# A change to a kernel

A Trainium2 kernel in raw Bass. Each change is traced through the code before it is run; then its result is given, and at the end why.

## The inputs

From the reference program:

~~~python
D_MODEL = 1024
BATCH = 1
SEQ = 512
DEPTH = 1
HEAD_DIM = 64
NORM_EPS = 1e-6
RWKV_HEADS = 8
RWKV_WIDTH = RWKV_HEADS * HEAD_DIM
LORA_DECAY = 64
LORA_AAA = 64
LORA_GATE = 128
RWKV_COLS = 3 * RWKV_WIDTH + LORA_DECAY + LORA_AAA + LORA_GATE
RWKV_SPLITS = (RWKV_WIDTH, 2 * RWKV_WIDTH, 3 * RWKV_WIDTH,
               3 * RWKV_WIDTH + LORA_DECAY, 3 * RWKV_WIDTH + LORA_DECAY + LORA_AAA)
RWKV_GN_EPS = 64e-5
CONV_WIDTH = 512
CONV_K = 3
CONV_COLS = 3 * CONV_WIDTH
ATTN_GROUPS = ((128, 1), (512, 4), (2048, 16))
HEADS_PER_GROUP = 4
ATTN_HEADS = HEADS_PER_GROUP * len(ATTN_GROUPS)
ATTN_WIDTH = ATTN_HEADS * HEAD_DIM
ATTN_COLS = 3 * ATTN_WIDTH
ATTN_OUT_WIDTH = HEADS_PER_GROUP * HEAD_DIM
ALIBI_MAX_EXP = 8.0
N_BRANCH = 3
GATE_COLS = N_BRANCH * D_MODEL
IN_COLS = RWKV_COLS + CONV_COLS + ATTN_COLS + GATE_COLS
IN_SPLITS = (RWKV_COLS, RWKV_COLS + CONV_COLS, RWKV_COLS + CONV_COLS + ATTN_COLS)
D_FF = ((8 * D_MODEL + 767) // 768) * 256
~~~

The reference program's inputs, by name, type and shape:

~~~text
x: float32 [1, 512, 1024]
norm_mix_pre: float32 [1, 1024]
norm_mix_post: float32 [1, 1024]
norm_ffn_pre: float32 [1, 1024]
norm_ffn_post: float32 [1, 1024]
w_in: float32 [1, 1024, 8704]
rwkv_mu: float32 [1, 1792]
rwkv_w0: float32 [1, 512]
rwkv_w_up: float32 [1, 64, 512]
rwkv_a0: float32 [1, 512]
rwkv_a_up: float32 [1, 64, 512]
rwkv_g_up: float32 [1, 128, 512]
rwkv_k_k: float32 [1, 512]
rwkv_k_a: float32 [1, 512]
rwkv_r_k: float32 [1, 8, 64]
rwkv_ln_w: float32 [1, 512]
rwkv_ln_b: float32 [1, 512]
conv_w: float32 [1, 3, 512]
w_branch: float32 [1, 1280, 1024]
w_out: float32 [1, 1024, 1024]
w_ffn_in: float32 [1, 1024, 5632]
w_ffn_out: float32 [1, 2816, 1024]
~~~

## The kernel

This version passes the check below. Parts that the changes do not touch are left out, as marked.

~~~python
import math
from contextlib import ExitStack
import concourse.bass as bass
from concourse import mybir
def hybrid_layer(nc, x, norm_mix_post, norm_ffn_pre, norm_ffn_post, w_in, rwkv_w_up, rwkv_a_up, rwkv_g_up,
                 rwkv_ln_w, rwkv_ln_b, w_branch, w_out, w_ffn_in, w_ffn_out, x_t, channel_params, out, spill):
    F = mybir.dt.float32
    R = mybir.dt.float32r
    I32 = mybir.dt.int32
    ALU = mybir.AluOpType
    ACT = mybir.ActivationFunctionType
    AX = mybir.AxisListType.X
    P = 128
    SEQ, D = x.shape[1], x.shape[2]
    NT = SEQ // P
    KT = D // P
# ... lines 17 to 50 left out
    N_MERGE, N_OUT, N_FIN, N_FOUT = D // SC, KT // 2, FT, FT // 2
    S_ATT = N_WIN + 1
    S_MERGE = [N_WIN] + [S_ATT + g for g in range(1, N_MERGE)]
    S_OUT = N_WIN + N_MERGE + 1
    S_FIN = S_OUT + N_OUT
    N_PLAIN = 6
    N_MIX = N_FIN - N_PLAIN
    S_FOUT = S_FIN + N_PLAIN
# ... lines 59 to 75 left out
    with ExitStack() as ctx:
# ... lines 77 to 79 left out
        def fixed(name, shape, dt=F):
# ... lines 81 to 87 left out
        a_hi = fixed("a_hi", [P, KT, SEQ], R)
        a_lo = fixed("a_lo", [P, KT, SEQ], R)
# ... lines 90 to 93 left out
        head_rows = nc.alloc_sbuf_tensor_at("head_rows", [P, 2 * P], F, offset=top[0])
# ... lines 95 to 105 left out
        def arena(name, shape, offset, dt=F):
# ... lines 107 to 197 left out
        N_FORMS = 7
        A11, S1, A12, S2, RS, S3, A22 = range(N_FORMS)
# ... lines 200 to 207 left out
        squares, row_at = arena("squares", [P, D], AT_FORM(S3))
# ... lines 209 to 216 left out
        a_norm, _ = arena("a_norm", [P, KT, SEQ], 4 * SEQ * 6)
        s_raw, _ = arena("s_raw", [P, 4, KT // 2, HALF], 4 * SEQ * 14)
        f_gate = nc.alloc_sbuf_tensor_at("f_gate", [P, SEQ], F, offset=AT_RUN)
        f_sig = nc.alloc_sbuf_tensor_at("f_sig", [P, SEQ], F, offset=AT_RUN + 4 * SEQ)
        def turned_over(name, shape, offset, dt=F):
# ... lines 222 to 230 left out
        t12_raw = nc.alloc_sbuf_tensor_at("t12_raw", [P, 2 * BLK], F, offset=AT_RUN)
# ... lines 232 to 236 left out
        ps = ctx.enter_context(nc.psum_tensor("ps", [P, 8, SEQ], F))
# ... lines 238 to 242 left out
        def sem(name):
            return ctx.enter_context(nc.semaphore(name))
# ... lines 245 to 255 left out
        win_loaded, dil_loaded, conv_loaded = sem("win_loaded"), sem("dil_loaded"), sem("conv_loaded")
# ... lines 257 to 269 left out
        turned, h_hi_ready, h_lo_ready = sem("turned"), sem("h_hi_ready"), sem("h_lo_ready")
# ... lines 271 to 281 left out
        kk_ready, sq_ready, ssq_done, ssq_ready = Signal("kk_ready"), Signal("sq_ready"), Signal("ssq_done"), Signal("ssq_ready")
        norm_ready, ops_ready, g_ready, rk_ready = Signal("norm_ready"), Signal("ops_ready"), Signal("g_ready"), Signal("rk_ready")
        toks_done, toks_ready, bonus_done = Signal("toks_done"), Signal("toks_ready"), Signal("bonus_done")
        mt_done, mt_ready = Signal("mt_done", NH // 2), Signal("mt_ready", NH // 2)
        pairs_ready, halves_ready = Signal("pairs_ready"), Signal("halves_ready")
        excess_done, excess_turned = Signal("excess_done", LEVELS - 1), Signal("excess_turned", LEVELS - 2)
        cross_done, cross_ready = Signal("cross_done"), Signal("cross_ready")
        w_done, w_ready = Signal("w_done"), Signal("w_ready")
        x_done, x_ready = Signal("x_done", 2), Signal("x_ready", 2)
        u_done, u_ready = Signal("u_done", 2), Signal("u_ready", 2)
        s_done, s_ready = Signal("s_done", 2), Signal("s_ready", 2)
        y_done = Signal("y_done", 2)
        y_mid, y_sq, y_var = Signal("y_mid"), Signal("y_sq"), Signal("y_var")
        y_std, y_ready, y_turned, y_a_ready = Signal("y_std"), Signal("y_ready"), Signal("y_turned"), Signal("y_a_ready")
        state_zero = sem("state_zero")
        y_hi_ready, y_lo_ready = sem("y_hi_ready"), sem("y_lo_ready")
        att_tile_done = sem("att_tile_done")
        att_merged, pair_merged, merged_ready = sem("att_merged"), sem("pair_merged"), sem("merged_ready")
        branch_read = sem("branch_read")
        z_tile_done, z_root, x1_ready = sem("z_tile_done"), sem("z_root"), sem("x1_ready")
        f_gate_ready, f_read = sem("f_gate_ready"), sem("f_read")
        silu_sig, f_act_ready, f_hi_ready, f_lo_ready = sem("silu_sig"), sem("f_act_ready"), sem("f_hi_ready"), sem("f_lo_ready")
        row_ready = sem("row_ready")
        class Later:
            def __init__(self, earlier, used):
# ... lines 307 to 314 stand in the diff
        lo_group_landed = [sem(f"form_lo_landed_{i}") for i in range(len(lo_groups))]
        group_of = lambda f: [f in group for group in lo_groups].index(True)
        a_normed = after_turns(xm_ready)
        s_made = after_turns(lora_ready)
        form_hi_ready = after_turns(gate_ready)
        form_neg_ready = after_turns(z_done)
        b_hi_made = after_turns(g_done)
        b_lo_made = after_turns(z_ready)
        t1_made = after_turns(sig_ready)
        t2_made = after_turns(sums_run)
        t3_made = after_turns(exps_ready)
        t4_made = after_turns(kk_ready)
        t12_hi_made = after_turns(sq_ready)
        t12_lo_made = after_turns(ssq_done)
        t4_hi_made = after_turns(ssq_ready)
        t4_lo_made = after_turns(norm_ready)
        late_hi_made = after_turns(ops_ready)
        late_neg_made = after_turns(g_ready)
        late_lo_first = after_turns(rk_ready)
        p1_done = after_turns(toks_done)
        q5_done = after_turns(toks_ready)
        c11_done = after_turns(bonus_done)
        u2_done = after_turns(pairs_ready)
        c12_done = after_turns(halves_ready)
        u3_done = after_turns(cross_done)
# ... lines 340 to 411 left out
        K1, K2 = slice(0, KT // 2), slice(KT // 2, KT)
        a_block = {A11: a_norm[:, K1, EARLY], A12: a_norm[:, K2, EARLY], A22: a_norm[:, K2, LATE]}
        s_block = {S1: s_raw[:, 0], S2: s_raw[:, 1], S3: s_raw[:, 2], RS: s_raw[:, 3]}
        form_raw = lambda f: a_block[f] if f in a_block else s_block[f]
        FORM_ORDER = [A11, A12, A22, S1, S2, S3, RS]
# ... lines 417 to 435 left out
            def link(self, ins):
                self.k += 1
                ins.then_inc(self.sem, 1)
                self.eng.wait_ge(self.sem, self.turn * self.per + self.base + self.k)
# ... lines 440 to 447 left out
        def _(sp):
# ... lines 449 to 465 left out
            for i, (k0, k1) in enumerate(PIECES):
# ... lines 467 to 484 left out
            sp.dma_start(cols(CONV_T, 3 * CJ), sd[:, SPILL_CONV:SPILL_CONV + 3 * CJ]).then_inc(conv_loaded, 16)
# ... lines 486 to 510 left out
            sp.wait_ge(pv_done, N_PAIRS)
            sp.wait_ge(spilled[1 - last], SPILLED[1 - last])
            sp.wait_ge(spilled[last], SPILLED[last] - 16)
            sp.dma_start(g_att[:, 0:KT // 2], gate[2][:, 0:KT // 2]).then_inc(g_att_loaded[0], 16)
            sp.wait_ge(spilled[last], SPILLED[last])
            sp.dma_start(g_att[:, KT // 2:KT], gate[2][:, KT // 2:KT]).then_inc(g_att_loaded[1], 16)
            load_merge(1)
            sp.wait_ge(y_lo_ready, BT)
            load_gates(0)
            load_gates(1)
            for g in range(2, N_MERGE):
                load_merge(g)
                sp.wait_ge(pair_merged, g - 1)
                load_gates(g)
            for m in range(N_OUT):
                par.b = (S_OUT + m) % 2
                load(S_OUT + m, [(half2(par.b), wo[m])])
                if m == 0:
                    sp.wait_ge(slot_used, S_ATT + 1)
                    sp.dma_start(x_in[:], x[0].rearrange("(t p) d -> p t d", p=P)).then_inc(xin_loaded, 16)
                    sp.dma_start(gain_mix[:], norm_mix_post.broadcast_to((P, D))).then_inc(gains_loaded, 16)
                if m == 1:
                    sp.wait_ge(slot_used, S_OUT)
                    sp.wait_ge(pair_merged, N_MERGE)
                    sp.dma_start(gain_pre[:], norm_ffn_pre.broadcast_to((P, D))).then_inc(gains_loaded, 16)
            wf2 = w_ffn_in[0].rearrange("(k p) (half n c) -> n half p k c", p=P, c=P, half=2)
# ... lines 537 to 545 stand in the diff
                sp.wait_ge(t4_made.sem, t4_made.base + s + 1)
                if s == 0:
                    sp.wait_ge(late_lo_first.sem, late_lo_first.base + 1)
                else:
                    sp.wait_ge(late_lo_landed[s % 2].sem, late_lo_landed[s % 2].base + 16 * ((s + 1) // 2))
            for s in range(N_MIX):
                if s < 2:
                    sp.wait_ge(lo_ready, lo_of(S_FOUT + s - 2))
                else:
                    mix_raw_free(s - 2)
                dst = w_raw[:, mix_buf(s)].rearrange("p (half k c) -> p half k c", k=KT, half=2)
                for half in range(2):
                    sp.dma_start(dst[:, half], wf2[N_PLAIN + s, half]).then_inc(mix_loaded[s % 2].sem, 16)
            for m in range(N_FOUT):
                par.b = (S_FOUT + m) % 2
                if m < 2:
                    mix_raw_free(N_MIX - 2 + m)
                load(S_FOUT + m, [(half2(par.b), wd[m])])
                if m == 1:
                    sp.wait_ge(c21_done.sem, c21_done.base + N_MIX)
                    sp.dma_start(gain_ffn[:], norm_ffn_post.broadcast_to((P, D))).then_inc(gain_ffn_loaded, 16)
            sp.wait_ge(out_stored, 16 * NT)
        def raw_value(n, i=None, stride=2):
            extra = sum(1 for m in range(S_FIN, min(n + 1, S_FOUT)) if m % 2 == n % 2)
            value = 16 * (n // 2 + n % 2 + extra)
            if i is None:
                return value
            return i * (stride // 2 * (32 if n >= S_FIN else 16)) + value
        @block.gpsimd
        def _(pool):
# ... lines 576 to 578 left out
            def low(n, b):
                pool.wait_ge(hi_ready, n + 1)
                for q in range(LO_PARTS):
                    c = slice(q * SLOT // LO_PARTS, (q + 1) * SLOT // LO_PARTS)
                    g.tensor_tensor(w_lo[:, b, c], w_raw[:, b, c], w_hi[:, b, c].bitcast(F), ALU.subtract).then_inc(lo_ready, 1)
            for i, (k0, k1) in enumerate(PIECES):
# ... lines 585 to 589 left out
                g.tensor_tensor(w_lo[:, 0, c], w_raw[:, 0, c], w_hi[:, 0, c].bitcast(F),
# ... lines 591 to 612 left out
            low(2, 0)
# ... lines 614 to 619 left out
            low(3, 1)
            for lv in range(LEVELS):
                if lv == LEVELS // 2:
                    low(4, 0)
# ... lines 624 to 638 left out
            low(5, 1)
            with pool.Fori(3, S_REST // 2 + 1, 1) as i:
                for b in range(2):
                    low(i * 2 + b, b)
# ... lines 643 to 649 left out
                                     pattern=[[1, 2 * P]], channel_multiplier=-HD))
                last = g.affine_select(out=rows, in_=rows, compare_op=ALU.is_ge, fill=0.0, base=HD - 1,
                                       pattern=[[-1, 2 * P]], channel_multiplier=HD)
                if kind < NK - 1:
                    link(last)
            last.then_inc(dist_ready, 1)
            pool.wait_ge(dist_ready, 3)
            with pool.Fori(S_REST // 2 + 1, (S_FIN + 1) // 2, 1) as i:
                for b in range(2):
                    low(i * 2 + b, b)
            def form_low(f):
                pool.wait_ge(form_neg_ready.sem, form_neg_ready.base + FORM_ORDER.index(f) + 1)
                pool.dma_start(form_lo[f][:], form_raw(f), accum_op=ALU.add).then_inc(lo_group_landed[group_of(f)], 16)
            def b_low(s):
                b = mix_buf(s)
                pool.wait_ge(b_hi_made.sem, b_hi_made.base + s + 1)
                g.tensor_tensor(w_lo[:, b, 0:2 * BLK], w_raw[:, b, 0:2 * BLK], w_hi[:, b, 0:2 * BLK].bitcast(F),
                                ALU.subtract).then_inc(b_lo_made.sem, 1)
            def t12_low(s):
                b = mix_buf(s)
                pool.wait_ge(t12_hi_made.sem, t12_hi_made.base + s + 1)
                g.tensor_tensor(w_lo[:, b, 2 * BLK:], t12_of(s)[:], w_hi[:, b, 2 * BLK:].bitcast(F),
                                ALU.subtract).then_inc(t12_lo_made.sem, 1)
            def late_low(s):
                pool.wait_ge(late_neg_made.sem, late_neg_made.base + s)
# ... lines 675 to 695 stand in the diff
            t12_low(1)
            late_low(1)
            for n in range(N_MIX - 2):
                b_low(n + 2)
                t12_low(n + 2)
                late_low(n + 2)
            low(S_FOUT, S_FOUT % 2)
            with pool.Fori((S_FOUT + 1) // 2, N_SLOTS // 2, 1) as i:
                for b in range(2):
                    low(i * 2 + b, b)
        @block.scalar
        def _(act):
            s = nc.scalar
            ch = Chain(act, act_chain)
            link = ch.link
            def high(n, loaded, b):
                act.wait_ge(raw_loaded[b], loaded)
                if not (isinstance(n, int) and n < 2):
                    act.wait_ge(slot_used, n - 1)
                s.copy(w_hi[:, b], w_raw[:, b]).then_inc(hi_ready, 1)
            def root_mean_square(src, junk, c, root, squared, n, done):
                s.activation(junk, src, ACT.Square, accum_out=stat[:, c:c + 1]).then_inc(squared, 1)
                act.wait_ge(squared, n)
                s.activation(stat[:, root:root + 1], stat[:, c:c + 1], ACT.Sqrt, bias=stat[:, S_EPS:S_EPS + 1],
                             scale=1.0 / D).then_inc(done, 1)
# ... lines 721 to 729 left out
            def high_turned(t):
                for half in range(2):
                    act.wait_ge(turned, 2 * t + half + 1)
                    s.copy(a_hi[:, 4 * half:4 * half + 4, t * P:(t + 1) * P], turned_half(t, half)).then_inc(h_hi_ready, 1)
# ... lines 734 to 736 left out
            for i, (k0, k1) in enumerate(PIECES):
# ... lines 738 to 754 left out
            for i in range(NT):
# ... lines 756 to 758 left out
                s.copy(a_hi[:, 2 * i:2 * i + 2], x_ct[:, 2 * i:2 * i + 2]).then_inc(a_hi_ready, 1)
# ... lines 760 to 951 left out
            for g in range(N_MERGE):
# ... lines 953 to 956 left out
                s.copy(a_hi[:, 2 * g:2 * g + 2], merged[:, 2 * g:2 * g + 2]).then_inc(merged_ready, 1)
# ... lines 958 to 961 left out
            z_root_of(0, 0, S_FIN)
            z_root_of(1, 0, S_FIN)
            high_turned(0)
            high(S_FIN, raw_value(S_FIN), S_FIN % 2)
            high_turned(1)
            z_root_of(2, 0, S_FIN)
            z_root_of(3, 0, S_FIN)
            high_turned(2)
            high(S_FIN + 1, raw_value(S_FIN + 1), (S_FIN + 1) % 2)
# ... lines 971 to 976 left out
            def plain_high(n):
                high(S_FIN + n, raw_value(S_FIN + n), (S_FIN + n) % 2)
            def form_high(f):
                if f in a_block:
                    act.wait_ge(a_normed.sem, a_normed.base + (2 if f == A11 else 4))
                else:
                    act.wait_ge(s_made.sem, s_made.base + (S1, S2, S3, RS).index(f) + 1)
                s.copy(form_hi[f][:], form_raw(f)).then_inc(form_hi_ready.sem, 1)
                s.activation(form_lo[f][:], form_raw(f), ACT.Copy, scale=-1.0).then_inc(form_neg_ready.sem, 1)
# ... lines 986 to 1010 left out
            def t4_high(m):
                act.wait_ge(t4_made.sem, t4_made.base + m + 1)
                if m < 2:
                    act.wait_ge(slot_used, S_FOUT)
                else:
                    act.wait_ge(c21_done.sem, c21_done.base + m - 1)
                s.copy(late_hi[:, m % 2, 2 * BLK:], t4_of(m)).then_inc(t4_hi_made.sem, 1)
# ... lines 1018 to 1026 left out
                if m < 2:
                    act.wait_ge(slot_used, S_FOUT)
                else:
                    act.wait_ge(up2_made.sem, up2_made.base + m - 1)
                s.copy(q5_sb[:, m % 2], y_ps(m)).then_inc(q5_kept.sem, 1)
            def sigmoid_1(m):
                act.wait_ge(c11_done.sem, c11_done.base + m + 1)
                if m > 0:
                    act.wait_ge(f1_made.sem, f1_made.base + m)
                s.activation(gate_1[:], c11_ps(m), ACT.Sigmoid).then_inc(sig1_ready.sem, 1)
            def sigmoid_2(m):
                act.wait_ge(c21_done.sem, c21_done.base + m + 1)
                if m > 0:
                    act.wait_ge(f_act_ready, N_PLAIN + m)
                s.activation(gate_2[:], x_ps(m), ACT.Sigmoid).then_inc(sig2_ready.sem, 1)
            def f_high(m):
                act.wait_ge(f_act_ready, 2 * m + 2)
                if m >= 2:
                    act.wait_ge(slot_used, S_FOUT + m - 1)
                else:
                    freed = (p1_done, q5_done)[m]
                    act.wait_ge(freed.sem, freed.base + N_MIX)
                s.copy(f_hi[m % 2][:], f_all[:, 2 * m:2 * m + 2]).then_inc(f_hi_ready, 1)
            def first_out_high(m):
                act.wait_ge(u2_done.sem, u2_done.base + N_MIX - 1 + m)
# ... lines 1052 to 1070 stand in the diff
            b_high(1)
            plain_sigmoid(5)
            keep_p1(0)
            late_high(0)
# ... lines 1075 to 1082 stand in the diff
                if n == 0:
                    keep_p1(1)
                if n + 2 < N_MIX:
                    b_high(n + 2)
                if 0 < n < N_MIX - 1:
                    keep_p1(n + 1)
                if n + 2 < N_MIX:
                    t12_high(n + 2)
                else:
                    first_out_high(n + 2 - N_MIX)
                if n > 0:
                    sigmoid_2(n - 1)
                if n + 1 < N_MIX:
                    t4_high(n + 1)
                    keep_q5(n + 1)
                if n + 2 < N_MIX:
                    late_high(n + 2)
                else:
                    f_high(n + 2 - N_MIX)
            sigmoid_2(N_MIX - 1)
            for m in range(2, N_FOUT):
                high(S_FOUT + m, raw_value(S_FOUT + m), (S_FOUT + m) % 2)
                f_high(m)
            for t in range(NT + 1):
                if t < NT:
# ... lines 1108 to 1112 left out
        def _(dve):
# ... lines 1114 to 1116 left out
            def add_normed(t, xin, gain, dst, done):
# ... lines 1118 to 1121 left out
                v.tensor_tensor(dst[:, t], xin[:, t], row[:], ALU.add).then_inc(done, 1)
# ... lines 1123 to 1125 left out
            link(v.tensor_scalar(params[:, C_OMKA:C_OMKA + NJ], params[:, C_KA:C_KA + NJ], -1.0, 1.0, ALU.mult, ALU.add))
            pre = [params[:, C_PRE + k:C_PRE + k + 1] for k in range(KT)]
            for k in range(KT):
                dve.wait_ge(b_hi_ready, k + 1)
                v.scalar_tensor_tensor(out=b_lo[:, k], in0=x_ct[:, k], scalar=pre[k], in1=b_hi[:, k].bitcast(F),
                                       op0=ALU.mult, op1=ALU.subtract).then_inc(b_lo_ready, 1)
                for i, (k0, k1) in enumerate(PIECES):
                    if k == k1 - 1:
# ... lines 1134 to 1139 left out
                        v.tensor_tensor(w_lo[:, 1, c], w_raw[:, 1, c], w_hi[:, 1, c].bitcast(F),
                                        ALU.subtract).then_inc(second_lo_ready if k1 < KT else lo_ready, 1 if k1 < KT else LO_PARTS)
            link(v.memset(proj[:, 0:RT, 0:PAD], 0.0))
            for k in range(1, KT):
# ... lines 1144 to 1146 left out
                v.tensor_tensor(sq_sum[:], sq_sum[:], sq_x[:, k % 2], ALU.add).then_inc(sq_added, 1)
# ... lines 1148 to 1155 left out
            def low_part(i):
                dve.wait_ge(a_hi_ready, i + 1)
                k = slice(2 * i, 2 * i + 2)
                v.tensor_tensor(a_lo[:, k], x_ct[:, k], a_hi[:, k].bitcast(F), ALU.subtract).then_inc(a_lo_ready, 1)
            MIXED_AFTER = {N_RWKV - 3: (0, 2 * NJ), N_RWKV - 2: (2 * NJ, 3 * NJ), N_RWKV - 1: (3 * NJ, RT)}
            def mix_tokens(T, j0, j1):
# ... lines 1162 to 1177 left out
                for dst, (before, now) in parts:
                    last = v.tensor_tensor(dst, dst, now, ALU.add)
                return last
            slope = [2.0 ** (-8.0 * (a + 1) / (HG * NG)) for a in range(HG * NG)]
            def window_bias():
# ... lines 1183 to 1187 left out
                for hh in range(HG):
                    last = v.scalar_tensor_tensor(out=bias_win[:, hh], in0=dist_f[:], scalar=-slope[hh],
                                                  in1=mask_f[:], op0=ALU.mult, op1=ALU.add)
                link(last)
            def dilated_bias():
# ... lines 1193 to 1199 left out
                for gi in range(1, NG):
                    mask = ahead_f if DILATION[gi] == STRIDE else skip_f
                    for hh in range(HG):
                        last = v.scalar_tensor_tensor(out=bias_dil[:, hh, (gi - 1) * P:gi * P], in0=step_f[:],
                                                      scalar=-STRIDE * slope[gi * HG + hh], in1=mask[:],
                                                      op0=ALU.mult, op1=ALU.add)
# ... lines 1206 to 1237 left out
            def later_tap(k):
                for t in range(CJ):
                    last = v.scalar_tensor_tensor(out=cols(X0 + t)[:, 0], in0=proj[:, C0 + t, k:k + SEQ], scalar=tap(k, t),
                                                  in1=cols(X0 + t)[:, 0], op0=ALU.mult, op1=ALU.add)
                last.then_inc(conv_step, 1)
            def first_taps():
                dve.wait_ge(conv_loaded, 16)
# ... lines 1245 to 1260 left out
            def rwkv(T):
# ... lines 1262 to 1273 left out
                v.tensor_tensor(sig[:, :, low_j], z[:, :, low_j], base[:, :, low_j].broadcast_to((P, 2, NJ // 2, P)), ALU.add)
                for b in range(2):
                    last = v.tensor_tensor(sig[:, :, high_j, own[b]], z[:, :, high_j, other[b]],
                                           base[:, :, high_j].broadcast_to((P, 2, NJ // 2, HD)), ALU.add)
# ... lines 1278 to 1282 left out
                link(v.tensor_tensor_scan(cum[:].rearrange("p j t -> p (j t)"), chunk_run[:],
                                          sig[:, 0].rearrange("p j t -> p (j t)"), 0.0, ALU.mult, ALU.add))
                v.tensor_tensor(prev[:], cum[:], sig[:, 0], ALU.subtract).then_inc(sums_run.sem, 1)
                link(v.tensor_tensor(k2[:], sig[:, 1], par(C_KA), ALU.mult))
                link(v.tensor_tensor(k2[:], k2[:], par(C_OMKA), ALU.add))
# ... lines 1288 to 1309 left out
                for i, pair in enumerate(MT_PAIRS):
# ... lines 1311 to 1328 left out
                v.tensor_tensor(first(0), first(0), qb[:].rearrange("p h (n b) -> p (h n) b", b=1),
                                ALU.add).then_inc(pairs_ready.sem, 1)
# ... lines 1331 to 1338 left out
                for lv in range(1, LEVELS - 1):
# ... lines 1340 to 1344 left out
                    if lv == LEVELS - 2:
                        need(excess_turned, lv - 1)
                        link(v.tensor_tensor(tt[:], tt[:], ident_pair[:].unsqueeze(1).broadcast_to((P, NH, HD)), ALU.add))
                    need(excess_done, lv)
                    for a, hs, to, landed in LANDED:
                        dst = first_half[lv](tt[to, hs]).rearrange("p h n b -> p (h n) b")
                        last = v.tensor_tensor(dst, dst, ps[landed, a, 0:P].rearrange("p (m b) -> p m b", b=1 << lv),
                                               ALU.add)
# ... lines 1353 to 1368 left out
                for c in range(2):
                    need(s_done, c)
                    for h in range(2):
                        last = v.tensor_tensor(state[own[h], :, h], state[own[h], :, h],
                                               ps[own[h], 1, 0:NJ * HD].rearrange("p (j v) -> p j v", j=NJ), ALU.add)
# ... lines 1374 to 1382 left out
                for c in range(2):
                    last = v.tensor_reduce(by_pair(small[own[c], 40:40 + NH]), y_ps[c], AX, ALU.add)
# ... lines 1385 to 1391 left out
                link(v.tensor_reduce(small[:, 48:48 + NH], y2[:], AX, ALU.add))
                v.tensor_scalar(small[:, 48:48 + NH], small[:, 48:48 + NH], 1.0 / HD, GN_EPS, ALU.mult, ALU.add).then_inc(y_var.sem, 1)
# ... lines 1394 to 1402 left out
                link(v.tensor_tensor(y1[:], y1[:], lnw[1], ALU.add))
                link(v.tensor_tensor(y1[:], y1[:], y2[:], ALU.add))
# ... lines 1405 to 1419 left out
            def softmax_input(p):
                kind = p // 2
                dve.wait_ge(scores_done, p + 1)
                for u in (2 * p, 2 * p + 1):
# ... lines 1424 to 1428 left out
                    if kind == 0:
                        v.scalar_tensor_tensor(out=pb[:, 0, P:2 * P], in0=sc[:, 0, P:2 * P], scalar=HD ** -0.5,
                                               in1=bias_win[:, hh, P:2 * P], op0=ALU.mult, op1=ALU.add)
                    t0 = 1 - kind
                    last = v.scalar_tensor_tensor(out=pb[:, t0:NT], in0=sc[:, t0:NT], scalar=HD ** -0.5,
                                                  in1=(bias_win, bias_dil)[kind][:, hh].unsqueeze(1).broadcast_to((P, NT - t0, 2 * P)),
                                                  op0=ALU.mult, op1=ALU.add)
# ... lines 1436 to 1446 left out
            def low_parts(t0, t1):
                for t in range(t0, t1):
                    dve.wait_ge(y_hi_ready, t + 1)
                    v.tensor_tensor(y_lo(t), y_part(t), y_hi(t).bitcast(F), ALU.subtract).then_inc(y_lo_ready, 1)
# ... lines 1451 to 1475 left out
            link(v.tensor_tensor(den[row4, 0], den[row4, 0], den[row4, 1], ALU.add))
# ... lines 1477 to 1479 left out
            for j in range(2):
# ... lines 1481 to 1484 left out
                v.tensor_tensor(y_c[:, j], y_c[:, j], term, ALU.add).then_inc(y_c_ready, 1)
# ... lines 1486 to 1495 left out
            for g in range(N_MERGE):
# ... lines 1497 to 1499 left out
                for br in range(2):
# ... lines 1501 to 1503 left out
                    last = v.tensor_tensor(pair, pair, tmp[:], ALU.add)
# ... lines 1505 to 1508 left out
                v.tensor_tensor(a_lo[:, 2 * g:2 * g + 2], pair, a_hi[:, 2 * g:2 * g + 2].bitcast(F), ALU.subtract).then_inc(a_lo_ready, 1)
# ... lines 1510 to 1522 left out
            def widened(t):
                dve.wait_ge(z_root, t + 1)
                for half in range(2):
                    c = slice(half * SEQ, (half + 1) * SEQ)
                    v.scalar_tensor_tensor(out=x1_wide[:, t, c], in0=x_gained[:, t, c], scalar=sigma(t), in1=z_gained[:, t % 2, c],
                                           op0=ALU.mult, op1=ALU.add).then_inc(wide_ready, 1)
            def low_turned(t):
                for half in range(2):
                    dve.wait_ge(h_hi_ready, 2 * t + half + 1)
                    c = slice(t * P, (t + 1) * P)
                    k = slice(4 * half, 4 * half + 4)
                    v.tensor_tensor(a_lo[:, k, c], turned_half(t, half), a_hi[:, k, c].bitcast(F), ALU.subtract).then_inc(h_lo_ready, 1)
            def z_to_x1(t):
                link(v.tensor_tensor(x1[:, t], z_of(t), gain_mix[:], ALU.mult))
            def x1_of(t):
                link(v.reciprocal(z_rstd(t), sigma(t)))
                v.scalar_tensor_tensor(out=x1[:, t], in0=x1[:, t], scalar=z_rstd(t), in1=x_in[:, t],
                                       op0=ALU.mult, op1=ALU.add).then_inc(x1_ready, 1)
            z_with_gains(0)
            z_to_x1(0)
            widened(0)
            x1_of(0)
            z_with_gains(1)
            z_to_x1(1)
            widened(1)
            low_turned(0)
            low_turned(1)
            z_with_gains(2)
            widened(2)
            z_with_gains(3)
            widened(3)
            low_turned(2)
            low_turned(3)
            x1_of(1)
            z_to_x1(2)
            x1_of(2)
            z_to_x1(3)
            x1_of(3)
            for t in range(NT):
                dve.wait_ge(x1_root, t + 1)
# ... lines 1563 to 1568 stand in the diff
                bank = (S_FIN + n) % 2 * 2
                dve.wait_ge(slot_used, n + S_FIN + 1)
                v.tensor_tensor(f_gate[:], ps[:, bank], row_scale[:], ALU.mult).then_inc(f_gate_ready, 1)
                v.tensor_tensor(f_all[:, n], ps[:, bank + 1], row_scale[:], ALU.mult).then_inc(f_read, 1)
                dve.wait_ge(f_read, n + 1)
                link(v.tensor_tensor(f_all[:, n], f_all[:, n], f_gate[:], ALU.mult))
                dve.wait_ge(silu_sig, n + 1)
# ... lines 1576 to 1583 stand in the diff
            def mixed_forms():
                dve.wait_ge(a_normed.sem, a_normed.base + 4)
                late_1, late_2 = a_norm[:, K1, LATE], a_norm[:, K2, LATE]
                v.tensor_tensor(s_block[S1], late_1, late_2, ALU.subtract).then_inc(s_made.sem, 1)
                dve.wait_ge(s_made.sem, s_made.base + 1)
                v.tensor_tensor(s_block[S2], s_block[S1], a_block[A11], ALU.subtract).then_inc(s_made.sem, 1)
                v.tensor_tensor(s_block[S3], a_block[A11], late_1, ALU.subtract).then_inc(s_made.sem, 1)
                dve.wait_ge(s_made.sem, s_made.base + 2)
                v.tensor_tensor(s_block[RS], s_block[S2], a_block[A12], ALU.add).then_inc(s_made.sem, 1)
            def raw_block(s, i):
                return w_raw[:, mix_buf(s), i * BLK:(i + 1) * BLK]
            def t12(s):
                dve.wait_ge(mix_loaded[s % 2].sem, mix_loaded[s % 2].base + 32 * (s // 2 + 1))
                if s > 1:
                    dve.wait_ge(t12_lo_made.sem, t12_lo_made.base + s)
                    dve.wait_ge(t4_made.sem, t4_made.base + s)
                t = t12_of(s)
                v.tensor_tensor(t[:, 0:BLK], raw_block(s, 0), raw_block(s, 2), ALU.add).then_inc(t1_made.sem, 1)
                dve.wait_ge(t1_made.sem, t1_made.base + s + 1)
                v.tensor_tensor(t[:, BLK:], t[:, 0:BLK], raw_block(s, 3), ALU.add).then_inc(t2_made.sem, 1)
            def t3(s):
                v.tensor_tensor(raw_block(s, 2), raw_block(s, 2), raw_block(s, 3), ALU.add).then_inc(t3_made.sem, 1)
            def t4(s):
                dve.wait_ge(t2_made.sem, t2_made.base + s + 1)
                if s > 1:
                    dve.wait_ge(t4_lo_made.sem, t4_lo_made.base + s)
                v.tensor_tensor(t4_of(s), t12_of(s)[:, BLK:], raw_block(s, 1), ALU.add).then_inc(t4_made.sem, 1)
            def t4_low(s):
                dve.wait_ge(t4_hi_made.sem, t4_hi_made.base + s + 1)
                v.tensor_tensor(late_lo[:, s % 2, 2 * BLK:], t4_of(s), late_hi[:, s % 2, 2 * BLK:].bitcast(F),
                                ALU.subtract).then_inc(t4_lo_made.sem, 1)
            def first_late_low():
                dve.wait_ge(late_hi_made.sem, late_hi_made.base + 1)
                v.tensor_tensor(late_lo[:, 0, 0:2 * BLK], w_raw[:, mix_buf(0), 2 * BLK:], late_hi[:, 0, 0:2 * BLK].bitcast(F),
                                ALU.subtract).then_inc(late_lo_first.sem, 1)
            def gate_of_1(s):
                dve.wait_ge(sig1_ready.sem, sig1_ready.base + s + 1)
                v.tensor_tensor(gate_1[:], c11_ps(s), gate_1[:], ALU.mult).then_inc(gate1_made.sem, 1)
            def less_u2(s):
                dve.wait_ge(u2_done.sem, u2_done.base + s + 1)
                dve.wait_ge(q5_kept.sem, q5_kept.base + s + 1)
                v.tensor_tensor(y_ps(s), q5_sb[:, s % 2], x_ps(s), ALU.subtract).then_inc(y_less.sem, 1)
            def act_1(s):
                dve.wait_ge(c12_done.sem, c12_done.base + s + 1)
                dve.wait_ge(gate1_made.sem, gate1_made.base + s + 1)
                v.tensor_tensor(f_all[:, N_PLAIN + s, EARLY], y_ps(s), gate_1[:], ALU.mult).then_inc(f1_made.sem, 1)
            def up_of_2(s):
                dve.wait_ge(u3_done.sem, u3_done.base + s + 1)
                if s > 0:
                    dve.wait_ge(f_act_ready, N_PLAIN + s)
                v.tensor_tensor(up_2[:], q5_sb[:, s % 2], x_ps(s), ALU.subtract).then_inc(up2_made.sem, 1)
            def act_2(s):
                dve.wait_ge(sig2_ready.sem, sig2_ready.base + s + 1)
                v.tensor_tensor(gate_2[:], x_ps(s), gate_2[:], ALU.mult).then_inc(gate2_made.sem, 1)
                dve.wait_ge(gate2_made.sem, gate2_made.base + s + 1)
                dve.wait_ge(up2_made.sem, up2_made.base + s + 1)
                dve.wait_ge(f1_made.sem, f1_made.base + s + 1)
                v.tensor_tensor(f_all[:, N_PLAIN + s, LATE], up_2[:], gate_2[:], ALU.mult).then_inc(f_act_ready, 1)
            def f_low(m):
                dve.wait_ge(f_hi_ready, m + 1)
# ... lines 1644 to 1676 stand in the diff
                    t4(n + 2)
                act_1(n)
                up_of_2(n)
                if n + 2 >= N_MIX:
                    f_low(n + 2 - N_MIX)
            act_2(N_MIX - 1)
            for m in range(2, N_FOUT):
                f_low(m)
            dve.wait_ge(gain_ffn_loaded, 16)
            for t in range(NT):
                add_normed(t, x1, gain_ffn, x1, row_ready)
        @block.tensor
        def _(pe):
            t_ = nc.tensor
            def three(dst, w0, w1, a0, a1, first, last):
                t_.matmul(dst, w0, a0, start=first, stop=False)
                t_.matmul(dst, w0, a1, start=False, stop=False)
                return t_.matmul(dst, w1, a0, start=False, stop=last)
            def part_ready(n, q):
                pe.wait_ge(lo_ready, lo_of(n, q))
            def by_channel(n, b, bank, ahi, alo, col_tiles=(0, 1)):
                wh = w_hi[:, b].rearrange("p (k c) -> p k c", k=KT)
                wl = w_lo[:, b].rearrange("p (k c) -> p k c", k=KT)
                for m in col_tiles:
                    c = slice(m * P, (m + 1) * P)
# ... lines 1702 to 1718 left out
            def turn_wide(t):
                for half in range(2):
                    pe.wait_ge(wide_ready, 2 * t + half + 1)
                    if t >= 2:
                        pe.wait_ge(h_lo_ready, (0, 0, 1, 5)[t] + half)
# ... lines 1724 to 1738 left out
            for i, (k0, k1) in enumerate(PIECES):
# ... lines 1740 to 1755 left out
            for n in range(2, N_RWKV):
# ... lines 1757 to 1760 left out
                ahi, alo = (b_hi, b_lo) if n < N_UNSCALED else (a_hi, a_lo)
# ... lines 1762 to 1764 left out
            def rwkv(T):
# ... lines 1766 to 1773 left out
                def fill_steps(count):
                    for _ in range(count):
# ... lines 1776 to 1784 left out
                        a = (a_lo if step == 1 else a_hi)[:, kt]
# ... lines 1786 to 1921 left out
            def fill_left(count):
                for _ in range(count):
# ... lines 1924 to 1935 left out
                    a = (a_lo if step == 1 else a_hi)[:, kt]
# ... lines 1937 to 1960 left out
            def turn_probs(u):
# ... lines 1962 to 1964 left out
                for i, (n, k, g) in enumerate(blocks(u // HG)):
# ... lines 1966 to 1968 left out
            def outputs(p):
# ... lines 1970 to 1976 left out
                for i, (n, k, g) in enumerate(bl):
# ... lines 1978 to 2071 left out
            def out_unit(m, t, ks=(0, 1)):
                return by_token(S_OUT + m, (S_OUT + m) % 2, lambda k: a_hi[:, 2 * m + k], lambda k: a_lo[:, 2 * m + k],
# ... lines 2074 to 2095 left out
            def first_ffn(tokens, col, ks):
                b = S_FIN % 2
# ... lines 2098 to 2100 left out
                for k in ks:
                    if tokens.start == 0 and col == 0 and k % 2 == 0:
                        part_ready(S_FIN, k // 2)
                    last = three(ps[:, 2 * b + col, tokens], wh[:, k, c], wl[:, k, c], a_hi[:, k, tokens], a_lo[:, k, tokens],
# ... lines 2105 to 2107 left out
            pe.wait_ge(h_lo_ready, 4)
# ... lines 2109 to 2114 left out
            pe.wait_ge(h_lo_ready, 2 * NT)
            first_ffn(late, 0, range(KT))
            first_ffn(late, 1, range(KT)).then_inc(slot_used, 1)
            n, par = S_FIN + 1, (S_FIN + 1) % 2
            by_channel(n, par, 2 * par, a_hi, a_lo, (0,))
# ... lines 2120 to 2123 left out
            by_channel(n, par, 2 * par, a_hi, a_lo, (1,)).then_inc(slot_used, 1)
            for n in range(2, N_PLAIN):
                pe.wait_ge(f_read, n - 1)
                by_channel(n + S_FIN, (S_FIN + n) % 2, 2 * ((S_FIN + n) % 2), a_hi, a_lo).then_inc(slot_used, 1)
# ... lines 2128 to 2142 left out
            def p1(s):
                form_ready(s, A11)
# ... lines 2145 to 2149 left out
                early_product(s, x_ps(s), 0, A11, True).then_inc(p1_done.sem, 1)
# ... lines 2151 to 2163 left out
            def c12(s):
                form_ready(s, RS)
# ... lines 2166 to 2170 left out
                late_product(s, y_ps(s), 1, RS).then_inc(c12_done.sem, 1)
            def u3(s):
                form_ready(s, S3)
                late_product(s, x_ps(s), 0, S3).then_inc(u3_done.sem, 1)
# ... lines 2175 to 2186 left out
            for s in range(N_MIX - 1):
# ... lines 2188 to 2195 left out
            s = N_MIX - 1
# ... lines 2197 to 2199 left out
            pe.wait_ge(gate1_made.sem, gate1_made.base + N_MIX)
# ... lines 2201 to 2203 left out
            pe.wait_ge(gate2_made.sem, gate2_made.base + N_MIX - 1)
            ffn_out(0, 0, True)
            c21(s)
            pe.wait_ge(f1_made.sem, f1_made.base + N_MIX)
            ffn_out(0, 3, True)
            pe.wait_ge(gate2_made.sem, gate2_made.base + N_MIX)
# ... lines 2210 to 2239 left out
~~~

## The check

Each version is built for the chip and then run in the instruction-level simulator with its race detector on. The run must end, and the outputs must be finite and agree with the reference within bounds. A version can fail by a data race, a semaphore race, a deadlock, NaN or inf, wrong values, a read of memory that it has not written, or a refusal by the build. The simulator fills memory that was never written with NaN and refuses most reads of bytes that still belong to an earlier tile. The race detector takes semaphore waits and drains, with what follows from them, as order. Queue order serves between TensorE's matmuls and transposes, except in the row-tile case below; on another engine it does not order a compute instruction's write after an earlier compute instruction's read, whatever the distance. It also counts as data races, when nothing orders them, two engines on one PSUM bank and 32-partition quadrant, reads included; two matmuls from different row tiles of one tiling mode into one bank and quadrant; and two Pool instructions in which different Q7 cores both read or both write the same 16 partitions, the cores being counted from each operand's start partition. A wait on an engine's compute instruction covers its earlier compute instructions. Most reads of SBUF or PSUM bytes last written under another tensor's name are refused, padding included.

## Change 1, to the kernel above

~~~diff
--- before.py
+++ after.py
@@ -307,8 +307,6 @@
                 self.sem, self.base = earlier, used
         def after_turns(signal):
             return Later(signal.sem, NT * signal.per)
-        a_copied = Later(conv_loaded, 16)
-        a_summed = [Later(sem(f"a_summed_{i}"), 0) for i in range(2)]
         mix_loaded = [Later(second_loaded[i], 16) for i in range(2, 4)]
         late_lo_landed = [Later(sem(f"late_lo_landed_{i}"), 0) for i in range(2)]
         lo_groups = [[A11, A12], [A22], [S1], [S2, RS, S3]]
@@ -537,9 +535,6 @@
             for n in range(N_PLAIN):
                 par.b = (S_FIN + n) % 2
                 dst = w_raw[:, par.b].rearrange("p (k half c) -> p k half c", k=KT, half=2)
-                if n == 2:
-                    sp.wait_ge(h_hi_ready, 2 * NT)
-                    sp.dma_start(a_norm[:], a_hi[:].bitcast(F)).then_inc(a_copied.sem, 16)
                 load(S_FIN + n, [(dst[:, :, 0], wf2[n, 0]), (dst[:, :, 1], wf2[n, 1])])
             def mix_raw_free(s):
                 sp.wait_ge(b_lo_made.sem, b_lo_made.base + s + 1)
@@ -675,21 +670,17 @@
                 pool.dma_start(late_lo[:, s % 2, 0:2 * BLK], w_raw[:, mix_buf(s), 2 * BLK:],
                                accum_op=ALU.add).then_inc(late_lo_landed[s % 2].sem, 16)
             low(S_FIN + 1, (S_FIN + 1) % 2)
-            pool.wait_ge(a_copied.sem, a_copied.base + 16)
-            pool.wait_ge(h_lo_ready, 2 * NT)
-            for half, k in enumerate((K1, K2)):
-                pool.dma_start(a_norm[:, k], a_lo[:, k].bitcast(F), accum_op=ALU.add).then_inc(a_summed[half].sem, 16)
             low(S_FIN + 2, (S_FIN + 2) % 2)
+            form_low(A11)
             low(S_FIN + 3, (S_FIN + 3) % 2)
-            form_low(A11)
             form_low(A12)
             form_low(A22)
             low(S_FIN + 4, (S_FIN + 4) % 2)
             form_low(S1)
             form_low(S2)
-            low(S_FIN + 5, (S_FIN + 5) % 2)
             form_low(S3)
             form_low(RS)
+            low(S_FIN + 5, (S_FIN + 5) % 2)
             b_low(0)
             t12_low(0)
             b_low(1)
@@ -1052,19 +1043,19 @@
                 high(S_FOUT + m, raw_value(S_FOUT + m), (S_FOUT + m) % 2)
             plain_sigmoid(0)
             plain_high(2)
+            form_high(A11)
             plain_sigmoid(1)
             plain_high(3)
-            form_high(A11)
             form_high(A12)
             form_high(A22)
             plain_sigmoid(2)
             plain_high(4)
             form_high(S1)
             form_high(S2)
+            form_high(S3)
+            form_high(RS)
             plain_sigmoid(3)
             plain_high(5)
-            form_high(S3)
-            form_high(RS)
             plain_sigmoid(4)
             b_high(0)
             t12_high(0)
@@ -1075,8 +1066,8 @@
             t12_high(1)
             keep_q5(0)
             sigmoid_1(0)
+            t4_high(0)
             late_high(1)
-            t4_high(0)
             for n in range(N_MIX):
                 if n > 0:
                     sigmoid_1(n)
@@ -1563,6 +1554,11 @@
                 link(v.tensor_tensor(x_root(t), x_root(t), sigma(t), ALU.mult))
                 link(v.reciprocal(x_root(t), x_root(t)))
                 v.tensor_scalar(row_diag[:, t], ident[:], x_root(t), None, ALU.mult).then_inc(diag_ready, 1)
+            dve.wait_ge(h_lo_ready, 2 * NT)
+            for j in range(KT // 2):
+                k = slice(2 * j, 2 * j + 2)
+                last = v.tensor_tensor(a_norm[:, k], a_hi[:, k].bitcast(F), a_lo[:, k].bitcast(F), ALU.add)
+            link(last)
             dve.wait_ge(rows_spread, 1)
             link(v.tensor_copy(row_scale[:], ps[:, 4]))
             def plain_act(n):
@@ -1576,8 +1572,6 @@
                 v.tensor_tensor(f_all[:, n], f_all[:, n], f_sig[:], ALU.mult).then_inc(f_act_ready, 1)
                 dve.wait_ge(f_act_ready, n + 1)
             def norm(j):
-                if j % 2 == 0:
-                    dve.wait_ge(a_summed[j // 2].sem, a_summed[j // 2].base + 16)
                 k = slice(2 * j, 2 * j + 2)
                 v.tensor_tensor(a_norm[:, k], a_norm[:, k], row_scale[:].unsqueeze(1).broadcast_to((P, 2, SEQ)),
                                 ALU.mult).then_inc(a_normed.sem, 1)
@@ -1644,33 +1638,41 @@
                 v.tensor_tensor(f_lo[m % 2][:], f_all[:, 2 * m:2 * m + 2], f_hi[m % 2][:].bitcast(F),
                                 ALU.subtract).then_inc(f_lo_ready, 1)
             plain_act(0)
+            norm(0)
+            norm(1)
             plain_act(1)
-            for j in range(4):
-                norm(j)
+            norm(2)
+            norm(3)
+            mixed_forms()
             plain_act(2)
-            mixed_forms()
             plain_act(3)
             dve.wait_ge(lo_group_landed[group_of(S1)], 16)
             t12(0)
             t3(0)
-            plain_act(4)
             dve.wait_ge(lo_group_landed[group_of(RS)], 16 * len(lo_groups[group_of(RS)]))
             t4(0)
+            plain_act(4)
             t12(1)
             t3(1)
             t4(1)
             plain_act(5)
             first_late_low()
-            for n in range(N_MIX):
+            gate_of_1(0)
+            less_u2(0)
+            t4_low(0)
+            t12(2)
+            t3(2)
+            act_1(0)
+            up_of_2(0)
+            t4(2)
+            t4_low(1)
+            for n in range(1, N_MIX):
                 gate_of_1(n)
                 less_u2(n)
                 if n + 2 < N_MIX:
                     t12(n + 2)
                     t3(n + 2)
-                if n > 0:
-                    act_2(n - 1)
-                else:
-                    t4_low(0)
+                act_2(n - 1)
                 if n + 1 < N_MIX:
                     t4_low(n + 1)
                 if n + 2 < N_MIX:
~~~

### Trace

**Step 1. The hunks, in order.**
- Signals: `a_copied` and `a_summed` go.
- SP: the DMA `a_norm <- a_hi` goes, with its wait `h_hi_ready >= 2 * NT`.
- Pool: the two accumulating DMAs into `a_norm` go, with waits on `a_copied` and `h_lo_ready`. `form_low(A11)` moves before `low(S_FIN + 3)`, and `low(S_FIN + 5)` moves after `form_low(RS)`.
- Scalar: `form_high(A11)` moves before `plain_sigmoid(1)`, and `form_high(S3)`, `form_high(RS)` before `plain_sigmoid(3)`. `t4_high(0)` and `late_high(1)` swap.
- Vector, after the row roots: a wait on `h_lo_ready`, four adds into `a_norm`, and a link.
- Vector `norm(j)`: the wait on `a_summed` goes.
- Vector main sequence: the norms, `mixed_forms`, and `t4(0)` move earlier. Trip n = 0 of the mix loop is peeled and reordered, and the loop starts at 1.

**Step 2. Removed signals.** Is any reader left? `a_copied` was read by Pool and `a_summed` by `norm`; both waits are removed. `conv_loaded` keeps its earlier use at 16 in `first_taps`. No printed line waits on the removed counts.

**Step 3. The new sum.** `v.tensor_tensor(a_norm[:, k], a_hi[:, k].bitcast(F), a_lo[:, k].bitcast(F), ALU.add)` takes three SBUF operands of shape [128, 2, 512], all from partition 0, as fp32. That is legal for VectorE. `a_hi` comes from ScalarE: the last `low_turned(3)` waited `h_hi_ready >= 2*3+1+1 = 8`. `a_lo` is VectorE's own, and `dve.wait_ge(h_lo_ready, 2 * NT)` waits for 8. Both inputs are therefore complete. The trips j = 0, 1, 3 write k = 0..1, 2..3, 6..7, so all eight are covered. `link(last)` waits on the last add before `norm` reads.

What held the `a_norm` bytes before? The arena lines are left out. The adds follow waits on `x1_root` for every t, on `h_lo_ready` 8 and, through `low_turned`, on `h_hi_ready` 8, so the old DMA's explicit `h_hi_ready` wait is covered. Nothing printed shows an unordered user.

**Step 4. Forms on ScalarE and Pool.** Does the earlier `form_high(A11)` block? It waits `a_normed + 2`. VectorE runs `plain_act(0)`, `norm(0)`, `norm(1)` before `plain_act(1)`, and `plain_act(0)` needs only `plain_sigmoid(0)`, issued earlier. Then A12 and A22 wait `a_normed + 4`, supplied by `norm(2)` and `norm(3)` after `plain_act(1)`; its sigmoid precedes A12. These close.

S1 through RS wait `s_made` 1..4. VectorE issues `mixed_forms()` before `plain_act(2)`, so the counts arrive without `plain_sigmoid(3)`. Pool's order A11, A12, A22, S1, S2, S3, RS matches `FORM_ORDER`, hence `form_neg_ready` values 1..7 match ScalarE's order too.

**Step 5. `t4(0)` before `plain_act(4)`.** VectorE first waits for the RS group, 16 * 3 = 48. Pool reaches `form_low(RS)` after `low(S_FIN + 4)`, which needs `plain_high(4)`; that needs slot `S_FIN + 2` finished. None of this needs `plain_act(4)`. `t12(0)` needs `mix_loaded[0]` at base + 32; SP issues that load after `lo_ready` for slot `S_FOUT - 2`, i.e. `S_FIN + 4`. This closes.

`low(S_FIN + 5)` follows RS on Pool and needs `plain_high(5)`, behind `plain_sigmoid(3)`, which `plain_act(3)` feeds. `t12(1)` waits for the second mix load, released by that low. No cycle appears here.

**Step 6. The ScalarE swap.** `t4_high(0)` waits `t4_made + 1` and `slot_used >= S_FOUT`. `t4(0)` is already issued by VectorE. The preceding `sigmoid_1(0)` waits for `c11_done`, as it did before. Swapping it with `late_high(1)` adds no printed dependency on `late_high(1)`.

**Step 7. The peeled trip, by hand.** N_MIX: D_FF = (8192 + 767) // 768 * 256 = 2816, or 22 tiles of 128, so 22 - 6 = 16 on the reading that FT counts these tiles. In any case the peeled code calls s = 2 unconditionally.

New VectorE order: `gate_of_1(0)`, `less_u2(0)`, `t4_low(0)`, `t12(2)`, `t3(2)`, `act_1(0)`, `up_of_2(0)`, `t4(2)`, `t4_low(1)`.

- `t4_low(0)` waits `t4_hi_made + 1`, from `t4_high(0)`, and increments `t4_lo_made` to base + 1.
- `t12(2)` waits `t12_lo_made + 2` (Pool's `t12_low(0)` and `t12_low(1)`) and `t4_made + 2` (`t4(0)`, `t4(1)`). Both are available.
- `act_1(0)` and `up_of_2(0)` wait for `c12_done` and `u3_done`, products of s = 0. TensorE's loop order is left out. The consumer of the t4 weights appears to be `c21`, since `t4_high(m)` for m >= 2 waits on `c21_done`.
- `t4(2)`: does its reuse wait hold? The lines are `if s > 1:` and `dve.wait_ge(t4_lo_made.sem, t4_lo_made.base + s)`, so it needs base + 2.

**Step 8. Who supplies base + 2?** The printed increment is in `t4_low`: `ALU.subtract).then_inc(t4_lo_made.sem, 1)`. By this point VectorE has issued only `t4_low(0)`, so the count is base + 1. The second increment comes from `t4_low(1)`, the very next call on the same queue, behind the wait.

Could an earlier use of the semaphore make up the difference? `t4_lo_made = after_turns(norm_ready)` sets its base to `NT * signal.per`, the total from the earlier turns. In the version before, trip 0 issued `t4_low(0)`, `t4_low(1)`, then `t4(2)`, which met exactly base + 2.

Could another engine issue `t4_low(1)`? It is a VectorE function, called on VectorE alone in the printed lines. The Trainium skill's PSUM page calls the VectorE queue strict FIFO, so the later subtract cannot pass the blocked wait. VectorE stops for ever.

**Step 9. The rest of the loop.** For n = 1: `t4_low(2)` comes before `t4(3)`, which needs base + 3, supplied by lows 0, 1 and 2. For n = 13: `t4_low(14)` comes before `t4(15)`, needing base + 15, supplied. For n = 15, `act_2(14)` runs and no t4 work remains. The fault is confined to the peeled trip.

**Step 10. Weighing.** The wait in `t4(2)` precedes its sole remaining supplier on one in-order queue, on every schedule. Other engines then stall: `t4_high(2)` lacks `t4_made + 3`, and the output stores never come. The new `a_norm` sums, the riskiest access otherwise, are held by `h_lo_ready`, the `x1_root` waits and `link(last)`; a race in the unseen arena lines is only possible. The forecast is a hang.

Verdict before the run: it deadlocks (chance of passing: 3 in 100).

### Result

The version deadlocked.

~~~text
DeadlockException: Deadlock detected!
simulate(): machine quiescent with 44 timeline(s) still parked — deadlock:
  core 0 I-1583: parked on SemWait { wait: SyncWait { sync_type: semaphore, id: 192, ant_name: Some("sums_run"), wait_mode: sem_ge_imm, wait_value: Some(8), wait_reg: None }, receive_overhead_ns: 4 }
  core 0 I-3190: parked on SemWait { wait: SyncWait { sync_type: semaphore, id: 198, ant_name: Some("norm_ready"), wait_mode: sem_ge_imm, wait_value: Some(6), wait_reg: None }, receive_overhead_ns: 7 }
  core 0 I-339: parked on SemWait { wait: SyncWait { sync_type: semaphore, id: 194, ant_name: Some("kk_ready"), wait_mode: sem_ge_imm, wait_value: Some(7), wait_reg: None }, receive_overhead_ns: 0 }
  core 0 I-655: parked on SemWait { wait: SyncWait { sync_type: semaphore, id: 195, ant_name: Some("sq_ready"), wait_mode: sem_ge_imm, wait_value: Some(8), wait_reg: None }, receive_overhead_ns: 35 }
  core 0 I-7998: parked on SemWait { wait: SyncWait { sync_type: semaphore, id: 222, ant_name: Some("y_mid"), wait_mode: sem_ge_imm, wait_value: Some(6), wait_reg: None }, receive_overhead_ns: 29 }
[cut]
~~~

## Trying a fix

Step 8 found it. `norm_ready >= 6` is VectorE's `t4(2)`, base 4 plus 2; `t4_low(1)` behind it is the missing increment. `kk_ready >= 7` is a wait for `t4(2)`'s result. Calling `t4_low(1)` first restores the order that the loop still keeps.

~~~diff
--- before.py
+++ after.py
@@ -1665,6 +1665,6 @@
             act_1(0)
             up_of_2(0)
+            t4_low(1)
             t4(2)
-            t4_low(1)
             for n in range(1, N_MIX):
                 gate_of_1(n)
~~~

`t4_low(1)` needs only `t4_high(1)`, which follows `t12_high(2)` on ScalarE and waits for `t4_made` base + 2, already supplied by `t4(1)`. It then raises `t4_lo_made` to base + 2 and `t4(2)` passes. Trips 1 to 15 already have this order. The remaining risk is a race that the hang hid, in left-out arena aliases under the earlier forms, `t4(0)` or the new `a_norm` sums; none is visible in the printed waits. Chance of passing: 82 in 100.

The patched version passed the check.

The run confirms that the hang is gone and shows no second fault in the simulator; the patched version was not run on a chip. The swap cures the fault and gives up only the early `t4(2)` ahead of `t4_low(1)`; the rest of the peeled order stays. The forecast's "Trips 1 to 15 already have this order" is false: trips 1 to 13 hold both calls, trip 14 only `t4_low(15)`, trip 15 neither.

## Why change 1 failed

On an in-order queue, a wait cannot be met by an increment that only a later instruction of the same queue gives. The rule follows from the code, with the Trainium skill's PSUM page: VectorE's queue is strict FIFO. The earlier kernel had the same wait, but issued `t4_low(1)` before `t4(2)`. A chip would hang too: the wait is unmeetable in that order (not run).

The trace in hindsight. The forecast of a hang was right, and step 8 decided it.

Step 4 is false in "`plain_act(0)` needs only `plain_sigmoid(0)`": the code also waits for `slot_used`, `n + S_FIN + 1`, and for `f_read`, `n + 1`. The conclusion there survives, since VectorE got past the forms to `t4(2)`, which also settles steps 5 and 6 as far as blocking up to that point goes. The patched version's run settles the rest.

Step 3 is also wrong in its list "j = 0, 1, 3": those trips cover six of the eight slices, and j = 2, which writes k = 4..5, is missing. The loop `for j in range(KT // 2):` runs it, with KT = 1024 / 128 = 8, so the conclusion that all eight are covered stands.

Step 3 rested on the left-out arena lines, and step 7 on left-out TensorE order and a guess that `c21` uses the t4 weights. The patched version keeps the new sums and passed, so the simulator found no race there.

To carry over. When a loop trip is peeled and its calls on one in-order engine are reordered, recount each wait against the increments issued before it on that queue; a bound such as base + s may count on a call that now stands after it.
